# A change to a kernel

A Trainium2 kernel in Tile. Each change is traced through the code before it is run; then its result is given, and at the end why.

## The inputs

From the reference program:

~~~python
D_MODEL = 1024
BATCH = 1
SEQ = 512
DEPTH = 1
HEAD_DIM = 64
DSA_HEADS = 8
DIFF_HEADS = 4
DIFF_DIM = 64
IDX_HEADS = 8
IDX_DIM = 64
TOPK_MAX = 256
D_FF = 4 * D_MODEL
ROPE_THETA = 10000.0
EPS = 1e-6
Q_BLOCK = 128
NEG = -1e30
DSA_W = DSA_HEADS * HEAD_DIM
DIFF_W = DIFF_HEADS * 2 * DIFF_DIM
MIX_W = DSA_W + DIFF_W
IN_SIZES = (DSA_W, DSA_W, DSA_W,
            IDX_HEADS * IDX_DIM, IDX_DIM, IDX_HEADS,
            DIFF_W, DIFF_W, DIFF_W)
IN_COLS = int(sum(IN_SIZES))
SPLIT_POINTS = tuple(int(v) for v in np.cumsum(IN_SIZES)[:-1])
f32 = jnp.float32
N_HEADS_ATTN = 8
N_KV_HEADS = 2
HEAD_DIM_ATTN = 64
ATTN_GROUP = N_HEADS_ATTN // N_KV_HEADS
WINDOW = 128
ATTN_BLOCK = WINDOW
N_REL_BUCKETS = 32
REL_MAX_DISTANCE = 128
N_HEADS_MLSTM = 4
HEAD_DIM_MLSTM = 128
MLSTM_CHUNK = 64
CONV_WIDTH = 5
ATTN_Q_W = N_HEADS_ATTN * HEAD_DIM_ATTN
ATTN_KV_W = N_KV_HEADS * HEAD_DIM_ATTN
MLSTM_W = N_HEADS_MLSTM * HEAD_DIM_MLSTM
MLSTM_GATE_W = 2 * 2 * N_HEADS_MLSTM
def setup_inputs(seed=0):
    out = dict(first_inputs(seed))
    for name, value in second_inputs(seed + 1).items():
        if name != "x":
            out[name + "_2"] = value
    return out
def setup_inputs(seed=0):
    import zlib
    import numpy as np
    out = dict(_drawn_inputs(seed))
    spreads = {}
    factors = {'g_post_mix': 2.721,
     'g_pre_mlp': 2.857,
     'g_post_mlp': 2.903,
     'lambda_q1': 8.0,
     'norm1_g_2': 8.0,
     'attn_q_gain_2': 8.0,
     'attn_k_gain_2': 8.0,
     'attn_sink_2': 8.0,
     'rel_bias_table_2': 2.926,
     'mlstm_conv_b_2': 64.0,
     'mlstm_out_gain_2': 8.0,
     'merge_b_2': 8.0,
     'norm2_g_2': 4.714,
     'b_router_group_2': 5.27,
     'b_router_expert_2': 7.163}
    for name, (base, spread) in spreads.items():
        noise = np.random.default_rng([zlib.crc32(name.encode()), seed]).standard_normal(out[name].shape)
        drawn = base * np.exp(spread * noise) if base else spread * noise
        out[name] = __import__('jax').numpy.asarray(drawn.astype(out[name].dtype))
    for name, factor in factors.items():
        out[name] = (out[name] * factor).astype(out[name].dtype)
    return out
~~~

## The kernel

This version passes the check below. Parts that the changes do not touch are left out, as marked.

~~~python
import math
from contextlib import ExitStack
import numpy as np
import concourse.bass as bass
import concourse.tile as tile
from concourse import mybir
F32 = mybir.dt.float32
F32R = mybir.dt.float32r
BF16 = mybir.dt.bfloat16
I32 = mybir.dt.int32
U32 = mybir.dt.uint32
AF = mybir.ActivationFunctionType
ALU = mybir.AluOpType
AX = mybir.AxisListType
PSUM = bass.MemoryType.PSUM
DRAM = bass.MemoryType.DRAM
P = 128
S = 512
NT = S // P
D = 1024
KD = D // P
# ... lines 22 to 76 left out
def tile_kernel(tc, I, out, dbg=None, stop=None):
# ... lines 78 to 80 left out
    const = root.enter_context(tc.tile_pool(name="const", bufs=1))
    small = root.enter_context(tc.tile_pool(name="small", bufs=4))
    wpool = tc.alloc_tile_pool(name="wpool", bufs=1)
    apool = tc.alloc_tile_pool(name="apool", bufs=1)
    hpool = tc.alloc_tile_pool(name="hpool", bufs=1, side="right")
    PS = {"pool": None, "lay": None}
    ident = const.tile([P, 128], F32, name="ident")
# ... lines 88 to 93 left out
    def uid():
        ctr[0] += 1
        return ctr[0]
    def psum_layout(**lay):
# ... lines 98 to 100 left out
        if lay:
            PS["pool"] = tc.alloc_tile_pool(name=f"ps{uid()}", bufs=1, space=PSUM, reuse_waits="tile")
# ... lines 103 to 106 left out
        nc.tensor.matmul(ps, ah, bh, start=first, stop=False)
        nc.tensor.matmul(ps, ah, bl, start=False, stop=False)
        nc.tensor.matmul(ps, al, bh, start=False, stop=last)
    def split(hi, lo, src, scale=None, lo_eng=nc.vector):
        if scale is None:
            nc.scalar.activation(hi, src, AF.Copy)
            return lo_eng.tensor_tensor(lo, src, hi.bitcast(F32), op=ALU.subtract)
        nc.scalar.activation(hi, src, AF.Copy, scale=scale)
        return nc.vector.scalar_tensor_tensor(lo, src, scale, hi.bitcast(F32), op0=ALU.mult, op1=ALU.subtract)
    WK = 2
    NRAW, NWS = 3, 12
    wload, lo_engine = [None], [nc.vector]
# ... lines 119 to 126 left out
        pool, tag, bufs = to
# ... lines 128 to 135 left out
    def lin_tok(A, w2d, cols, evac, KT=KD, r0=0, W=None):
        n = sum(c[1] for c in cols)
        W = W or weights(w2d, r0, KT, cols)
# ... lines 139 to 149 left out
    def lin_T(A, w2d, cols, evac, KT=KD, halves=None, W=None):
        nf = sum(c[1] for c in cols) // P
        W = W or weights(w2d, 0, KT, cols)
        def blk(ps, f, c0, c1, ks=range(KT)):
# ... lines 154 to 160 left out
        if halves:
            pss = [bank(tag) for tag in halves]
# ... lines 163 to 187 left out
    def run(*gens):
        for g in gens:
            for _ in g:
                pass
# ... lines 192 to 195 left out
        live = [[g, n, 0] for g, n in gens]
# ... lines 197 to 210 left out
    def transpose4(src, nblk=4):
        ps = bank("t")
# ... lines 213 to 229 left out
    def norm_to_A(xt, grow, t):
# ... lines 231 to 235 left out
        ss = small.tile([P, 1], F32, tag="ss", name=f"ss{uid()}")
        nc.vector.tensor_tensor(ss, s2[:, 0:1], s2[:, 1:2], op=ALU.add)
        rs = rstd(ss, 1, 1.0 / D)
        for c in range(2):
            cl = slice(c * 512, (c + 1) * 512)
# ... lines 241 to 253 left out
        if dbg is not None and name in dbg:
# ... lines 255 to 260 left out
    hp = nrm.enter_context(tc.tile_pool(name="nrm1", bufs=1))
    gv = hpool.tile([P, D], F32, tag="h", bufs=2, name="gv")[0:KD, 0:P]
# ... lines 263 to 267 left out
    for t in range(NT):
        xt.append(hp.tile([P, D], F32, name=f"xt{t}"))
# ... lines 270 to 276 left out
    for t in range(NT):
        for half in range(2):
            ps = transpose4(xt[t][:, half * 512:(half + 1) * 512])
            for j in range(4):
                k = half * 4 + j
                split(Ah[:, k, t * P:(t + 1) * P], Al[:, k, t * P:(t + 1) * P], ps[:, j * P:(j + 1) * P],
                      scale=gx[:, k:k + 1])
    for t in range(NT):
        h = hpool.tile([P, D], F32, tag="h", bufs=2, name=f"h{uid()}")
        ss = small.tile([P, 1], F32, tag="ss", name=f"ss{uid()}")
# ... lines 287 to 293 left out
    ap1 = att.enter_context(tc.tile_pool(name="att1", bufs=1, reuse_waits="tile"))
# ... lines 295 to 324 left out
    apA = spa.enter_context(tc.tile_pool(name="sparse", bufs=1, reuse_waits="tile"))
# ... lines 326 to 335 left out
        nc.vector.tensor_tensor(dst, t1, t2, op=ALU.add)
# ... lines 337 to 342 left out
    def ev_idx0(t, ps):
# ... lines 344 to 349 left out
        def post():
            tp = transpose4(r[:, 256:384], 1)
            cl = slice(t * P, (t + 1) * P)
# ... lines 353 to 358 left out
    def ev_rope(dst):
        def ev(t, ps):
            r = a2("r")
            rope(r.rearrange("p (h d) -> p h d", d=64), ps, t, 8)
            def post():
                tp = transpose4(r)
# ... lines 365 to 398 left out
    def softmax_scores(q, k, b, mask, scale, accum=None):
        n = (b + 1) * P
        ps = bank("s")
# ... lines 402 to 410 left out
        ps = transpose4(p, b + 1)
# ... lines 412 to 414 left out
    def pipeline(items, *stages):
        st = {}
        for i in range(len(items) + len(stages) - 1):
# ... lines 418 to 420 left out
            yield
    mt = {}
    oaT = big(apA, "oaT")
    def a_qk(it, _):
# ... lines 425 to 431 left out
    def a_pv(it, pT):
# ... lines 433 to 439 left out
        if h % 4 == 3:
            rc = small.tile([P, 4], F32, tag="rc4", name=f"rca{uid()}")
# ... lines 442 to 446 left out
        if h == 7:
            ps = transpose4(mt["a"])
            nc.scalar.activation(oaT[:, :, b * P:(b + 1) * P], ps.rearrange("p (j t) -> p j t", t=P), AF.Copy)
# ... lines 450 to 452 left out
    def d_qk(it, _):
# ... lines 454 to 456 left out
        acc = small.tile([P, 2], F32, tag="acc", bufs=8, name=f"acc{uid()}")
        p = [softmax_scores(qdT[o:o + 64, h, b * P:(b + 1) * P], kdT[o:o + 64, h, :n], b, mask, 0.125,
                            acc[:, k:k + 1]) for k, o in enumerate((0, 64))]
        rc = small.tile([P, 2], F32, tag="rc", bufs=8, name=f"rc{uid()}")
        nc.vector.reciprocal(rc, acc)
        nc.vector.tensor_scalar(rc[:, 1:2], rc[:, 1:2], nlam, None, op0=ALU.mult)
        nc.scalar.activation(p[1][:, :n], p[1][:, :n], AF.Copy, scale=rc[:, 1:2])
        nc.vector.scalar_tensor_tensor(p[0][:, :n], p[0][:, :n], rc[:, 0:1], p[1][:, :n], op0=ALU.mult, op1=ALU.add)
        return p[0]
    def d_pv(it, pT):
# ... lines 467 to 475 left out
        ss = small.tile([P, 4], F32, tag="ss4", name=f"ssd{b}")
        m = a2("mt")
        for h in range(4):
            nc.scalar.activation(m[:, h * P:(h + 1) * P], o_ps[:, h * P:(h + 1) * P], AF.Square,
                                 accum_out=ss[:, h:h + 1])
        rs = rstd(ss, 4, 1.0 / 128)
# ... lines 482 to 484 left out
        ps = transpose4(m)
        split(mixh[:, 4:8, b * P:(b + 1) * P], mixl[:, 4:8, b * P:(b + 1) * P],
              ps.rearrange("p (j t) -> p j t", t=P))
        blocks[0] += 1
    y = yq.tile([P, NT, D], F32, tag="y", name="y")
    w_out = I["w_out"][0]
    w_up = I["w_up"][0]
    def out_a(c):
        return lin_tok(A, w_out, [(c * 512, 512)],
                       lambda t, ps: nc.scalar.activation(y[:, t, c * 512:(c + 1) * 512], ps, AF.Copy), KT=4)
    bh = lambda nh: [(b, h) for b in range(NT) for h in range(nh)]
    run(lin_tok(A, w_in, cols_i, ev_idx0, W=per_row(us)), lin_tok(A, w_in, [(O_QI + 256, 256)], ev_idx1),
        lin_tok(A, w_in, [(O_QA, 512)], ev_rope(qaT)))
    weave((chain(lin_tok(A, w_in, [(O_KA, 512)], ev_rope(kaT)),
                 lin_tok(A, w_in, [(O_VA, 512)], lambda t, ps: nc.scalar.activation(
                     va[:, t, :, 0:64], ps.rearrange("p (h d) -> p h d", d=64), AF.Copy, scale=rx[:, t:t + 1]))), 16),
          (chain(scores(), best(1)), 40))
    weave((chain(lin_tok(A, w_in, [(O_VD, 512)], lambda t, ps: nc.scalar.activation(
                     vd[:, t, :], ps, AF.Copy, scale=rx[:, t:t + 1])),
# ... lines 504 to 507 left out
    for c in range(4):
        split(mixh[:, c, :], mixl[:, c, :], oaT[:, c, :])
    spa.close()
    xp = tc.alloc_tile_pool(name="xp", bufs=1, side="right", reuse_waits="tile")
    x1 = xp.tile([P, NT, D], F32, name="x1")
    for t in range(NT):
        nc.sync.dma_start(x1[:, t, :], x_in[t * P:(t + 1) * P, :])
    nrm = ExitStack()
    hp = nrm.enter_context(tc.tile_pool(name="nrm2", bufs=1, side="right", reuse_waits="tile"))
    g_post = load_row(hp, I["g_post_mix"], D, bufs=1)
    g_pre2 = load_row(hp, I["g_pre_mlp"], D, tag="grow2", bufs=1)
    def add_normed(t, y0, y1, st, g, gn):
        ss = small.tile([P, 1], F32, tag="ss", name=f"ss{uid()}")
        nc.vector.tensor_tensor(ss, st[:, 0, t:t + 1], st[:, 1, t:t + 1], op=ALU.add)
        rs = rstd(ss, 1, 1.0 / D)
        for c, (src, dst) in enumerate((y0, y1)):
            cl = slice(c * 512, (c + 1) * 512)
            nc.vector.scalar_tensor_tensor(dst, src, rs, g[:, cl], op0=ALU.mult, op1=ALU.mult)
            eng = nc.vector if c else nc.gpsimd
            eng.tensor_tensor(x1[:, t, cl], x1[:, t, cl], dst, op=ALU.add)
        norm_to_A(x1[:, t, :], gn, t)
    up0 = []
    def out_d():
        st = small.tile([P, 2, NT], F32, tag="st", bufs=2, name="st_mix")
        W = [per_row([wunit(w_out, 512 + u * WK * P, [(c * 512, 512)], *([(hp, "wx", 4)] if c else []))
# ... lines 533 to 536 left out
        for t in range(NT):
            while blocks[0] <= t:
                yield
            for c in range(2):
                ps = bank("mm")
                for k in range(4):
                    mm3(ps, mixh[:, 4 + k, t * P:(t + 1) * P], mixl[:, 4 + k, t * P:(t + 1) * P],
                        W[c][k][0], W[c][k][1], k == 0, k == 3)
# ... lines 545 to 548 left out
                yield
# ... lines 550 to 565 left out
    yq.release()
    mlp = ExitStack()
    up = mlp.enter_context(tc.tile_pool(name="mlp", bufs=1, reuse_waits="tile"))
    hp = up
    uT = up.tile([P, DFF // P, S], F32, name="uT")
    y = up.tile([P, NT, 512], F32, name="y2")
    def ev_up(c):
        def ev(f, ps):
            u = uT[:, c * 4 + f, :]
            nc.scalar.activation(u, ps, AF.Relu)
            nc.vector.tensor_tensor(u, u, u, op=ALU.mult)
        return ev
    dram = root.enter_context(tc.tile_pool(name="dram", bufs=1, space=DRAM))
    y_d = dram.tile([2 * S, D], F32, name="y_d")
    def clear_y(pool):
        zero = pool.tile([P, D], F32, name=f"zero{uid()}")
        nc.gpsimd.memset(zero, 0.0)
        for t in range(NT):
# ... lines 584 to 592 stand in the diff
            psum_layout(mm=5, t=3)
        else:
            run(lin_T(A, w_up, [(c * 512, 512)], ev_up(c)))
    g_post = load_row(up, I["g_post_mlp"], D, bufs=1)
    g_pre2 = load_row(up, I["norm1_g_2"], D, tag="grow2", bufs=1)
    def split_u(s, t0, t1):
        k = s % 2 * 4
        split(Ah[:, k:k + 4, t0:t1], Al[:, k:k + 4, t0:t1], uT[:, s * 4:s * 4 + 4, t0:t1])
    def lin_down(c, evac):
        cols = [(c * 512, 512)]
        ns = DFF // 512
        pss = [bank("mm") for _ in range(NT)]
        def step(t, s, W):
            for k in range(4):
                j = s % 2 * 4 + k
                mm3(pss[t], Ah[:, j, t * P:(t + 1) * P], Al[:, j, t * P:(t + 1) * P], W[k][0], W[k][1],
                    s == 0 and k == 0, s == ns - 1 and k == 3)
        for s in range(ns - 2):
            W = weights(w_down, s * 512, 4, cols)
# ... lines 612 to 616 left out
            for t in range(NT):
                step(t, s, W)
        W = weights(w_down, (ns - 2) * 512, 8, cols)
        split_u(ns - 2, 0, S)
        split_u(ns - 1, 0, S)
        for t in range(NT):
            step(t, ns - 2, W[0:4])
            tick()
            step(t, ns - 1, W[4:8])
            tick()
            evac(t, pss[t])
    st = small.tile([P, 2, NT], F32, tag="st", bufs=2, name="st_mlp")
    def ev0(t, ps):
        j = up.tile([P, 512], F32, tag="y1t", bufs=2, name=f"jk{uid()}")
        nc.scalar.activation(j, ps, AF.Square, accum_out=st[:, 0, t:t + 1])
        nc.vector.tensor_copy(y[:, t, :], ps)
    def ev1(t, ps):
        y1 = up.tile([P, 512], F32, tag="y1t", bufs=2, name=f"y1t{uid()}")
        nc.scalar.activation(y1, ps, AF.Square, accum_out=st[:, 1, t:t + 1])
# ... lines 636 to 638 left out
    dump("x1", x1)
    x1_d = dram.tile([S, D], F32, name="x1_d")
    for t in range(NT):
        nc.sync.dma_start(x1_d[t * P:(t + 1) * P, :], x1[:, t, :])
# ... lines 643 to 658 left out
    tp2 = att.enter_context(tc.tile_pool(name="tmp2", bufs=1, reuse_waits="tile"))
    ap2 = att.enter_context(tc.tile_pool(name="att2", bufs=1, reuse_waits="tile"))
    def a2(nm):
        return tp2.tile([P, 512], F32, tag="a2", bufs=7, name=f"{nm}{uid()}")
    gq = tc.alloc_tile_pool(name="gq", bufs=1, side="right", reuse_waits="tile")
# ... lines 664 to 669 left out
    for i, nm in enumerate(("attn_q_gain_2", "attn_k_gain_2")):
        for k in range(2):
            nc.sync.dma_start(vrow[64 + i:65 + i, k * 64:(k + 1) * 64], I[nm])
    ps = bank("t")
    nc.tensor.transpose(ps[:, 0:74], vrow, ident[0:74, 0:74])
# ... lines 675 to 687 left out
    ps = bank("t")
# ... lines 689 to 703 left out
    gv = gq.tile([P, NT, 2, 65], F32, name="gv")
    nc.gpsimd.memset(gv[:, :, :, 64:65], 1.0)
    def ev_gq(t, ps):
        r = a2("gq")
        nc.scalar.activation(r, ps, AF.Square)
        ss = small.tile([P, 8], F32, tag="ss8", name=f"ss8{uid()}")
        nc.vector.tensor_reduce(ss, r.rearrange("p (h d) -> p h d", d=64), axis=AX.X, op=ALU.add)
        rs = rstd(ss, 8, 1.0 / 64)
        nc.vector.tensor_tensor(r.rearrange("p (h d) -> p h d", d=64), ps.rearrange("p (h d) -> p h d", d=64),
                                rs[:, :, None].to_broadcast([P, 8, 64]), op=ALU.mult)
        for i in range(2):
            stack_heads(gqs[:, i * 4:i * 4 + 4], tp2.tile([P, 4, P], F32R, tag="a2", bufs=7, name=f"hl{uid()}"),
                        r[:, i * 256:(i + 1) * 256], t, eye)
    def ev_gkv(t, ps):
        r = a2("gk")
        nc.scalar.activation(gv[:, t, :, 0:64], ps[:, 128:256].rearrange("p (h d) -> p h d", d=64), AF.Copy)
        nc.scalar.activation(r[:, 0:128], ps[:, 0:128], AF.Square)
        ss = small.tile([P, 8], F32, tag="ss8", name=f"ss8{uid()}")
        nc.vector.tensor_reduce(ss[:, 0:2], r[:, 0:128].rearrange("p (h d) -> p h d", d=64), axis=AX.X, op=ALU.add)
        rs = rstd(ss[:, 0:2], 2, 1.0 / 64)
# ... lines 724 to 727 left out
        def post():
            tp = transpose4(r, 2)
            cl = slice(t * P, (t + 1) * P)
            split(gkh[:, :, cl], gkl[:, :, cl], tp[:, 0:256].rearrange("p (j t) -> p j t", t=P),
                  scale=vecs[:, 65:66])
        later(post)
    run(lin_tok(A, w_in2, [(0, 512)], ev_gq))
    run(lin_tok(A, w_in2, [(512, 256)], ev_gkv))
# ... lines 736 to 779 left out
    nc.scalar.activation(fl(e_), fl(e_), AF.Exp, scale=-1.0)
# ... lines 781 to 798 left out
    B = [g32(f"B{i}") for i in range(4)]
# ... lines 800 to 862 left out
    def g_qk(it, _):
# ... lines 864 to 873 left out
        ps = bank("s")
# ... lines 875 to 881 left out
        nc.scalar.activation(sm[:, :w], sm[:, :w], AF.Exp, scale=-1.0, bias=nb)
        return sm, k0, k1, w
    def g_tr(it, r):
        sm, k0, k1, w = r
        tp = transpose4(sm, k1 - k0 + 1)
        pT = a2("gpT")
        if it[1] % 2:
            nc.vector.tensor_copy(pT[:, :w], tp[:, :w])
        else:
            nc.scalar.activation(pT[:, :w], tp[:, :w], AF.Copy)
        return pT, k0, k1
    def g_pv(it, r):
# ... lines 894 to 899 left out
        for kb in range(k0, k1 + 1):
            nc.tensor.matmul(o_ps[:, n, 0:65], pT[:, (kb - k0) * P:(kb - k0 + 1) * P], gv[:, kb, h // 4, :],
# ... lines 902 to 904 left out
        es = small.tile([P, NT], F32, tag="es", name=f"es{h}")
        nc.scalar.activation(es, gs["nb", h], AF.Exp, bias=sink[:, h:h + 1])
        rc = small.tile([P, NT], F32, tag="rc4", name=f"rcg{h}")
# ... lines 908 to 914 left out
        if h % 2 == 1:
            tp = transpose4(gs["mt"])
            nc.scalar.activation(yaT[:, h // 2, :], tp, AF.Copy)
    flush()
    weave((chain(lin_T(A, w_in2, [(768, 512)], ev_conv(mq, 0)),
                 lin_T(A, w_in2, [(1280, 512)], ev_conv(mk, 4)),
                 lin_tok(A, w_in2, [(1792, 512)], lambda t, ps: nc.scalar.activation(
                     mv[:, t, :, 0:128], ps.rearrange("p (h d) -> p h d", d=128), AF.Copy))), 24),
# ... lines 923 to 931 left out
    def m_weights(h, r):
        for d in range(2):
            rp = bank("t")
            for T in range(NT):
                k = T if d == 0 else NT - 1 - T
                nc.tensor.transpose(rp[:, T * P:(T + 1) * P], mu[:, d, k, h:h + 1].to_broadcast([P, P]), ident)
# ... lines 938 to 941 left out
            for Sb in range(NT):
                kS = Sb if d == 0 else NT - 1 - Sb
                for T in (range(Sb, NT) if d == 0 else range(Sb + 1)):
                    src = rd if T == Sb else rp
                    nc.scalar.activation(w[:, wo(d, Sb, T):wo(d, Sb, T) + P], src[:, T * P:(T + 1) * P], AF.Exp,
                                         scale=-1.0, bias=B[abs(T - Sb)][:, d, kS, h:h + 1])
            r.append(w)
            yield
    def m_scores(h, wt):
        for Sb in range(NT):
# ... lines 952 to 958 left out
            yield
    def m_values(h, wt):
        hh = a2("hh")
        ss = small.tile([P, NT], F32, tag="ss4", name=f"ssm{h}")
        mt = a2("mmt")
        for T in range(NT):
            num = bank("o").rearrange("p (d c) -> p d c", d=2)
            for d in range(2):
                srcs = list(range(T + 1)) if d == 0 else list(range(T, NT))
# ... lines 968 to 970 left out
            rc = small.tile([P, 2], F32, tag="rc", bufs=8, name=f"rcm{uid()}")
# ... lines 972 to 977 left out
            nc.scalar.activation(mt[:, T * P:(T + 1) * P], hT, AF.Square, accum_out=ss[:, T:T + 1])
            yield
        rs = rstd(ss, NT, 1.0 / 128)
# ... lines 981 to 983 left out
        tp = transpose4(mt)
        nc.scalar.activation(ymT[:, h, :], tp, AF.Copy)
    def mlstm():
        wts = [[] for _ in range(4)]
        yield from m_weights(0, wts[0])
        for h in range(4):
            yield from m_scores(h, wts[h])
            if h < 3:
                yield from m_weights(h + 1, wts[h + 1])
            yield from m_values(h, wts[h])
    gate_d = dram.tile([16, P, S], F32, name="gate_d")
    def ev_gate(q):
        def ev(f, ps):
            g = wtp.tile([P, S], F32, tag="gt", bufs=3, name=f"gt{q}{f}")
            nc.scalar.activation(g, ps, AF.Tanh, scale=0.5, bias=mb(q * 4 + f))
# ... lines 999 to 1012 left out
    xp = tc.alloc_tile_pool(name="xp2", bufs=1, side="right", reuse_waits="tile")
    x2 = xp.tile([P, NT, D], F32, name="x2")
    for t in range(NT):
        nc.sync.dma_start(x2[:, t, :], x1_d[t * P:(t + 1) * P, :])
# ... lines 1017 to 1025 left out
    yml = br.tile([P, 4, S], F32R, name="yml")
    split(yah, yal, yaT)
    split(ymh, yml, ymT)
    uh, ul = Ah, Al
    for c in range(2):
        g1 = gate[:, c * 4:c * 4 + 4, :]
        g2 = gate[:, 8 + c * 4:12 + c * 4, :]
        def ev_a(f, ps):
            nc.vector.scalar_tensor_tensor(g1[:, f, :], g1[:, f, :], 1.0, ps, op0=ALU.add, op1=ALU.mult)
        def ev_m(f, ps):
            nc.vector.scalar_tensor_tensor(g2[:, f, :], g2[:, f, :], 1.0, ps, op0=ALU.add, op1=ALU.mult)
            nc.vector.tensor_tensor(g1[:, f, :], g1[:, f, :], g2[:, f, :], op=ALU.add)
            split(uh[:, c * 4 + f, :], ul[:, c * 4 + f, :], g1[:, f, :], scale=0.5)
        run(lin_T((yah, yal), I["w_branch_attn_2"][0], [(c * 512, 512)], ev_a, KT=4))
        run(lin_T((ymh, yml), I["w_branch_mlstm_2"][0], [(c * 512, 512)], ev_m, KT=4))
    br.release()
    yp.release()
    NE = 32
# ... lines 1044 to 1050 stand in the diff
    rt1 = tc.alloc_tile_pool(name="rt1", bufs=1, reuse_waits="tile")
    wr = rt1.tile([P, KD, 36], F32, name="wr")
    nc.sync.dma_start(wr[:, :, 0:4], I["w_router_group_2"][0].rearrange("(k p) g -> p k g", p=P))
    nc.sync.dma_start(wr[:, :, 4:36], I["w_router_expert_2"][0].rearrange("(k p) g -> p k g", p=P))
    nc.vector.tensor_tensor(wr, wr, gcol[:, :, None].to_broadcast([P, KD, 36]), op=ALU.mult)
    rb = rt1.tile([P, 36], F32, name="rb")
    nc.sync.dma_start(rb[:, 0:4], row_bcast(I["b_router_group_2"], 0, 4))
    nc.sync.dma_start(rb[:, 4:36], row_bcast(I["b_router_expert_2"], 0, 32))
    g_n2 = load_row(rt1, I["norm2_g_2"], D, bufs=1)
    LG = rtp.tile([P, NT, 36], F32, name="LG")
    h_d = dram.tile([S, D], F32, name="h_d")
    s2 = rt1.tile([P, NT, 2], F32, name="s2")
    def ev_o(c):
        def ev(t, ps):
            xc = x2[:, t, c * 512:(c + 1) * 512]
            nc.vector.tensor_tensor(xc, xc, ps, op=ALU.add)
            nc.scalar.activation(ps, xc, AF.Square, accum_out=s2[:, t, c:c + 1])
            hT = rt1.tile([P, 4, P], F32, tag="hT", bufs=2, name=f"hT2_{t}{c}")
# ... lines 1069 to 1077 left out
            def post():
                tp = transpose4(xc)
                nc.scalar.activation(hT.rearrange("p j t -> p (j t)"), tp, AF.Copy)
# ... lines 1081 to 1084 left out
            ss = small.tile([P, 1], F32, tag="ss", name=f"ss{uid()}")
            nc.vector.tensor_tensor(ss, s2[:, t, 0:1], s2[:, t, 1:2], op=ALU.add)
            rs[t] = rstd(ss, 1, 1.0 / D)
            h = rt1.tile([P, D], F32, tag="h", bufs=2, name=f"h2_{t}")
            for c_ in range(2):
                cl = slice(c_ * 512, (c_ + 1) * 512)
                nc.vector.scalar_tensor_tensor(h[:, cl], x2[:, t, cl], rs[t], g_n2[:, cl], op0=ALU.mult, op1=ALU.mult)
            nc.gpsimd.dma_start(h_d[t * P:(t + 1) * P, :], h)
        return ev
    rs = {}
    run(lin_tok(A, I["w_out_2"][0], [(0, 512)], ev_o(0)))
    run(lin_tok(A, I["w_out_2"][0], [(512, 512)], ev_o(1)))
    flush()
    dump("x2", x2)
    if stop == "x2":
        for q in (rt1, apool, wpool, rawp, rtp, xp):
            q.release()
        psum_layout()
        root.close()
        return
    rt1.release()
    apool.release()
    wpool.release()
    mo = ExitStack()
# ... lines 1109 to 1115 stand in the diff
        pool, tag, bufs = (rawp, "near", NEAR) if q < NEAR else (mp, "far", RING - NEAR)
# ... lines 1117 to 1135 stand in the diff
    ready += [fetch(plan.pop(0)) for _ in range(RING - NEAR)]
    def unit():
        if not ready:
            ready.append(fetch(plan.pop(0)))
        return ready.pop(0)
    def rt(nm, shape, dt=F32):
        return rtp.tile([P] + list(shape), dt, name=nm)
    iota = rt("iota", [128])
    nc.sync.dma_start(iota, cst[:, C_IOTA:C_IOTA + 128])
    io64 = rt("io64", [128])
    nc.sync.dma_start(io64, cst[:, C_IO64:C_IO64 + 128])
    hp_ = rt("half", [1])
    nc.sync.dma_start(hp_, cst[:, C_HALF:C_HALF + 1])
    ltb = rt("ltb", [128], BF16)
    oneb = rt("oneb", [128], BF16)
    recw = rt("recw", [2 * NT, NE])
    ltf = recw.rearrange("p q e -> p (q e)")[:, 0:128]
    nc.sync.dma_start(ltf, cst[:, C_LT:C_LT + 128])
    nc.vector.tensor_copy(ltb, ltf)
    nc.vector.memset(oneb, 1.0)
    tokc = rt("tokc", [8])
    nc.sync.dma_start(tokc, cst[:, C_TOK:C_TOK + 8])
    g4 = LG[:, :, 0:4]
    gm = rt("gm", [NT])
    nc.vector.tensor_reduce(gm, g4, axis=AX.X, op=ALU.max)
    gmb = gm[:, :, None].to_broadcast([P, NT, 4])
    oh4 = rt("oh4", [NT, 4])
    nc.vector.tensor_tensor(oh4, g4, gmb, op=ALU.is_equal)
    nc.vector.scalar_tensor_tensor(oh4, oh4, -1000.0, iota[:, None, 0:4].to_broadcast([P, NT, 4]),
                                   op0=ALU.mult, op1=ALU.add)
    gix = rt("gix", [NT])
    nc.vector.tensor_reduce(gix, oh4, axis=AX.X, op=ALU.min)
    nc.vector.tensor_tensor(oh4, oh4, gix[:, :, None].to_broadcast([P, NT, 4]), op=ALU.is_equal)
    esel = rt("esel", [NT, 8, 4])
    nc.vector.tensor_tensor(esel, LG[:, :, 4:36].rearrange("p t (g j) -> p t j g", g=4),
                            oh4[:, :, None, :].to_broadcast([P, NT, 8, 4]), op=ALU.mult)
    ein = rt("ein", [NT, 8])
    nc.vector.tensor_reduce(ein, esel, axis=AX.X, op=ALU.add)
    v8 = rt("v8", [NT, 8])
    i8 = rt("i8", [NT, 8], U32)
# ... lines 1176 to 1178 left out
    eid = rt("eid", [NT, 2])
# ... lines 1180 to 1182 left out
    ohe = rt("ohe", [2 * NT, NE])
    nc.vector.tensor_tensor(ohe, iota[:, None, 0:NE].to_broadcast([P, 2 * NT, NE]),
                            eid.rearrange("p t j -> p (t j)")[:, :, None].to_broadcast([P, 2 * NT, NE]),
                            op=ALU.is_equal)
    ohs = rt("ohs", [NT, NE], BF16)
# ... lines 1188 to 1190 left out
    for t in range(NT + 1):
        dst = pps[:, t * NE:(t + 1) * NE]
        for u in range(t):
            nc.tensor.matmul(dst, oneb, ohs[:, u, :], start=u == 0, stop=t == NT and u == NT - 1)
        if t < NT:
            nc.tensor.matmul(dst, ltb, ohs[:, t, :], start=t == 0, stop=True)
    prod = recw
    for t in range(NT):
        nc.vector.tensor_tensor(prod[:, 2 * t:2 * t + 2, :], ohe[:, 2 * t:2 * t + 2, :],
                                pps[:, None, t * NE:(t + 1) * NE].to_broadcast([P, 2, NE]), op=ALU.mult)
    pj = rt("pj", [2 * NT])
    nc.vector.tensor_reduce(pj, prod, axis=AX.X, op=ALU.add)
    rec = rt("rec", [2 * NT, NE], F32R)
    nc.vector.tensor_tensor(rec, ohe, tokc[:, :, None].to_broadcast([P, 2 * NT, NE]), op=ALU.mult)
    wgt = rt("wgt", [NT, 2])
    cmaxi = rt("cmaxi", [1], I32)
    cnti = rt("cnti", [NE], I32)
    def weigh():
        nc.vector.tensor_copy(cnti, pps[:, NT * NE:(NT + 1) * NE])
        gex = rt("gex", [NT, 4])
        nc.vector.tensor_tensor(gex, g4, gmb, op=ALU.subtract)
        nc.scalar.activation(gex, gex, AF.Exp)
        pg = rt("pg", [NT])
        nc.vector.tensor_reduce(pg, gex, axis=AX.X, op=ALU.add)
        nc.vector.reciprocal(pg, pg)
        e2 = rt("e2", [NT])
        nc.vector.tensor_tensor(e2, v8[:, :, 1], v8[:, :, 0], op=ALU.subtract)
        nc.scalar.activation(e2, e2, AF.Exp)
        den = rt("den", [NT])
# ... lines 1220 to 1223 left out
        cmax = rt("cmax", [1])
        nc.vector.tensor_reduce(cmax, pps[:, NT * NE:(NT + 1) * NE], axis=AX.X, op=ALU.max)
        nc.vector.tensor_copy(cmaxi, cmax)
        nc.vector.tensor_tensor(recw, ohe, wgt.rearrange("p t j -> p (t j)")[:, :, None].to_broadcast(
            [P, 2 * NT, NE]), op=ALU.mult)
    def onehots(ohp, base, io):
        oh = []
        for q in range(2 * NT):
            oh.append(ohp[:, q, :])
            nc.vector.tensor_scalar(oh[q], io, float(base), pj[:, q:q + 1], op0=ALU.add, op1=ALU.is_equal)
        return oh
    def slot_rows(pool, ps, oh, nm):
        for q in range(2 * NT):
            nc.tensor.matmul(ps, oh[q], rec[:, q], start=q == 0, stop=q == 2 * NT - 1)
        orf = pool.tile([P, NE], F32, name=f"orf{nm}")
        nc.vector.tensor_scalar(orf, ps, 0.0, 100001.0, op0=ALU.is_equal, op1=ALU.mult)
        nc.vector.scalar_tensor_tensor(orf, ps, -1.0, orf, op0=ALU.add, op1=ALU.add)
        ori = pool.tile([P, NE], I32, name=f"ori{nm}")
        nc.vector.tensor_copy(ori, orf)
        tki = pool.tile([P, NE], I32, name=f"tki{nm}")
        last = nc.vector.tensor_scalar(tki, ori, 1, None, op0=ALU.arith_shift_right)
        return orf, ori, tki, last
    def slot_weights(pool, ps, oh, nm):
        wsl = pool.tile([P, NE], F32, name=f"wsl{nm}")
        for q in range(2 * NT):
            nc.tensor.matmul(ps, oh[q].bitcast(F32), recw[:, q], start=q == 0, stop=q == 2 * NT - 1)
        nc.vector.tensor_copy(wsl, ps)
        return wsl
# ... lines 1252 to 1258 stand in the diff
        orf, _, tki, _ = slot_rows(rtp, tps_[:, blk * NE:(blk + 1) * NE], oh, f"m{blk}")
        g_, last = by_halves(f"gi{blk}", tki)
        if blk == 0:
            routed = last
            tail_ = tc.issue_after(last.ins)
# ... lines 1264 to 1287 stand in the diff
    def tr_bank(nm):
        return tr_ps.tile([P, 512], F32, tag="tr", name=f"{nm}{uid()}")
    def expert_x(xs, blk=""):
        xv = xs.rearrange("s (p j) -> s j p", j=4)
        tp = tr_bank("xt")
        for j in range(4):
            nc.tensor.transpose(tp[:, j * P:(j + 1) * P], xv[:, j, :], ident)
# ... lines 1295 to 1317 stand in the diff
        for k in range(4):
# ... lines 1319 to 1357 stand in the diff
        with tc.issue_after(first.ins):
            for i in (1, 2):
                xsb.append(mp.tile([P, 512], F32, name=f"xs{i}"))
                nc.gpsimd.memset(xsb[i], 0.0)
                gather(xsb[i], gi_[0][:, seq[i]:seq[i] + 1])
            for i in range(2):
                nc.gpsimd.memset(x1b[i], 0.0)
# ... lines 1365 to 1427 stand in the diff
    ovs = ExitStack()
    op = ovs.enter_context(tc.tile_pool(name="ov", bufs=1, reuse_waits="tile"))
    ops = ovs.enter_context(tc.tile_pool(name="ov_ps", bufs=1, space=PSUM))
    tb_i = dram.tile([2, NE, P], I32, name="tb_i")
    tb_w = dram.tile([NE, P], F32, name="tb_w")
    def overflow(blk):
        tb = ops.tile([P, 512], F32, tag="tr", name=f"tb{blk}")
        oh = onehots(op.tile([P, 2 * NT, P], F32R, tag="ohp", name=f"ohp{blk}"), blk * P, iota)
        _, orr, tk, _ = slot_rows(op, tb[:, 0:NE], oh, f"o{blk}")
        ws_ = slot_weights(op, tb[:, NE:2 * NE], oh, f"o{blk}")
        nc.sync.dma_start(tb_i[0].rearrange("e p -> p e"), tk)
        nc.sync.dma_start(tb_i[1].rearrange("e p -> p e"), orr)
        nc.sync.dma_start(tb_w.rearrange("e p -> p e"), ws_)
        with tc.For_i(0, NE, 1) as i:
            idx = op.tile([P, 2], I32, tag="idx", name=f"idx{blk}")
            wv = op.tile([P, 1], F32, tag="wv", name=f"wv{blk}")
            for k in range(2):
                nc.sync.dma_start(idx[:, k:k + 1], tb_i[k][bass.ds(i, 1), :].rearrange("o p -> p o"))
            nc.sync.dma_start(wv, tb_w[bass.ds(i, 1), :].rearrange("o p -> p o"))
            xs = op.tile([P, D], F32, tag="xs", name=f"oxs{blk}")
            nc.vector.memset(xs, 0.0)
            gather(xs, idx[:, 0:1], h_d[:, :])
            xT = op.tile([P, KD, P], F32, tag="xT", name=f"oxT{blk}")
            xv = xs.rearrange("s (p j) -> s j p", j=KD)
            for half in range(2):
                tp = ops.tile([P, 512], F32, tag="tr", name=f"otp{blk}{half}")
                for j in range(4):
                    nc.tensor.transpose(tp[:, j * P:(j + 1) * P], xv[:, half * 4 + j, :], ident)
                nc.vector.tensor_copy(xT[:, half * 4:half * 4 + 4, :].rearrange("p j s -> p (j s)"), tp)
            gu = []
            for nm, w_ in (("g", wg_d), ("u", wu_d)):
                w = op.tile([P, KD, 512], F32, tag="w" + nm, name=f"ow{nm}{blk}")
                nc.sync.dma_start(w, w_[bass.ds(i, 1)].rearrange("o (p j) f -> p (o j) f", j=KD))
                ps = ops.tile([P, 512], F32, tag="p" + nm, name=f"op{nm}{blk}")
                for j in range(KD):
                    nc.tensor.matmul(ps, xT[:, j, :], w[:, j, :], start=j == 0, stop=j == KD - 1)
                gu.append(ps)
            a_ = op.tile([P, 512], F32, tag="act", name=f"oact{blk}")
            nc.scalar.activation(a_, gu[0], AF.Silu)
            nc.vector.tensor_tensor(a_, a_, gu[1], op=ALU.mult)
            tp = ops.tile([P, 512], F32, tag="tr", name=f"oat{blk}")
            av = a_.rearrange("s (p j) -> s j p", j=4)
            for j in range(4):
                nc.tensor.transpose(tp[:, j * P:(j + 1) * P], av[:, j, :], ident)
            aT = op.tile([P, 4, P], F32, tag="aT", name=f"oaT{blk}")
            nc.vector.tensor_copy(aT.rearrange("p j s -> p (j s)"), tp)
            w = op.tile([P, 4, D], F32, tag="wd", name=f"owd{blk}")
            nc.sync.dma_start(w, wd_d[bass.ds(i, 1)].rearrange("o (p j) d -> p (o j) d", j=4))
            ys = op.tile([P, D], F32, tag="ys", name=f"oys{blk}")
            for dh in range(2):
                ps = ops.tile([P, 512], F32, tag=f"py{dh}", name=f"opy{blk}{dh}")
                for j in range(4):
                    nc.tensor.matmul(ps, aT[:, j, :], w[:, j, dh * 512:(dh + 1) * 512], start=j == 0, stop=j == 3)
                nc.scalar.activation(ys[:, dh * 512:(dh + 1) * 512], ps, AF.Copy, scale=wv)
            scatter(ys, idx[:, 1:2], y_d[:, :])
    most = nc.values_load(cmaxi[0:1, 0:1], min_val=0, max_val=S)
    with tc.If(most > P):
        clear_y(op)
        overflow(1)
        with tc.If(most > 2 * P):
            overflow(2)
            with tc.If(most > 3 * P):
                overflow(3)
        for t in range(NT):
            yt = op.tile([P, 2048], F32, tag="yt", bufs=2, name=f"yt{uid()}")
            nc.sync.dma_start(yt, y_d[2 * t * P:2 * (t + 1) * P, :].rearrange("(p j) d -> p (j d)", j=2))
            for k in range(2):
                nc.vector.tensor_tensor(x2[:, t, :], x2[:, t, :], yt[:, k * D:(k + 1) * D], op=ALU.add)
            nc.sync.dma_start(out[0, t * P:(t + 1) * P, :], x2[:, t, :])
# ... lines 1497 to 1506 left out
def kernel(**inputs):
# ... lines 1508 to 1511 left out
    for name in _INS:
        a = np.ascontiguousarray(inputs[name])
        arrays[f"in_{name}_dram"] = a
        args[name] = nc.dram_tensor(f"in_{name}_dram", a.shape, mybir.dt.from_np(a.dtype), kind="ExternalInput").ap()
    c = constants()
    arrays["in_cst_dram"] = c
    args["cst"] = nc.dram_tensor("in_cst_dram", c.shape, F32, kind="ExternalInput").ap()
    out = nc.dram_tensor("out_0_dram", (1, S, D), F32, kind="ExternalOutput").ap()
# ... lines 1520 to 1523 left out
~~~

## The check

Each version is built for the chip and then run in the instruction-level simulator with its race detector on. The run must end, and the outputs must be finite and agree with the reference within bounds. A version can fail by a data race, a semaphore race, a deadlock, NaN or inf, wrong values, a read of memory that it has not written, or a refusal by the build. The simulator fills memory that was never written with NaN and refuses most reads of bytes that still belong to an earlier tile. Tile gives a tile its slot at its first write; tiles of one tag take their slots in the order in which the code first writes them, while other ready work may be reordered; a deadlock over slots is found when the kernel is built. The race detector takes semaphore waits and drains, with what follows from them, as order. Queue order serves between TensorE's matmuls and transposes, except in the row-tile case below; on another engine it does not order a compute instruction's write after an earlier compute instruction's read, whatever the distance. It also counts as data races, when nothing orders them, two engines on one PSUM bank and 32-partition quadrant, reads included; two matmuls from different row tiles of one tiling mode into one bank and quadrant; and two Pool instructions in which different Q7 cores both read or both write the same 16 partitions, the cores being counted from each operand's start partition. A wait on an engine's compute instruction covers its earlier compute instructions. Most reads of SBUF or PSUM bytes last written under another tensor's name are refused, padding included.

## Change 1, to the kernel above

~~~diff
--- before.py
+++ after.py
@@ -584,9 +584,6 @@
             nc.sync.dma_start(y_d[2 * t * P:2 * (t + 1) * P, :].rearrange("(p j) d -> p j d", j=2),
                               zero[:, None, :].to_broadcast([P, 2, D]))
     for c in range(DFF // 512):
-        if c == 4:
-            with tc.issue_after(wload[0].ins):
-                clear_y(up)
         if c == 0:
             run(lin_T(A, w_up, [(0, 512)], ev_up(0), halves="ssoo", W=per_row(up0)))
             flush()
@@ -1044,7 +1041,6 @@
     SLOTS = 64
     NEAR = 4
     RING = 9
-    DIRECT = 2
     rtp = tc.alloc_tile_pool(name="rt", bufs=1, side="right", reuse_waits="tile")
     rawp = tc.alloc_tile_pool(name="rawp", bufs=1, side="right", reuse_waits="tile")
     psum_layout(mm=4, t=3, s=1)
@@ -1109,7 +1105,6 @@
     mp = mo.enter_context(tc.tile_pool(name="moe", bufs=1, reuse_waits="tile"))
     wg_d, wu_d, wd_d = I["w_expert_gate_2"][0], I["w_expert_up_2"][0], I["w_expert_down_2"][0]
     nf = [0]
-    loads = []
     def fetch(srcs):
         q = nf[0] % RING
         nf[0] += 1
@@ -1117,19 +1112,18 @@
         raw = pool.tile([P, 4096], F32, tag=tag, bufs=bufs, name=f"mr{uid()}")
         for i, src in enumerate(srcs):
             dst = raw[:, i * 2048:(i + 1) * 2048]
-            loads.append(nc.sync.dma_start(dst if len(src.shape) == 2 else dst.rearrange("p (c d) -> p c d", c=2), src))
+            nc.sync.dma_start(dst if len(src.shape) == 2 else dst.rearrange("p (c d) -> p c d", c=2), src)
         return raw
     def src_gu(e, h):
         return [w_[e].rearrange("(h p j) f -> h p (j f)", h=2, j=4)[h] for w_ in (wg_d, wu_d)]
     def src_d(e):
         return [wd_d[e].rearrange("(h c p) d -> h p c d", h=2, c=2)[h] for h in range(2)]
-    seq = list(range(NE))[::-1]
+    seq = [(e + NE // 2) % NE for e in range(NE)]
     plan = []
     for i in range(NE + 1):
-        if i < NE:
-            plan += [src_gu(seq[i], 0), src_gu(seq[i], 1)]
-        if i:
-            plan.append(src_d(seq[i - 1]))
+        gu_ = [src_gu(seq[i], 0), src_gu(seq[i], 1)] if i < NE else []
+        dn_ = [src_d(seq[i - 1])] if i else []
+        plan += dn_ + gu_ if i == NE - 1 else gu_ + dn_
     ready = [fetch(plan.pop(0)) for _ in range(NEAR)]
     xsb = [mp.tile([P, 512], F32, name="xs0")]
     nc.gpsimd.memset(xsb[0], 0.0)
@@ -1252,7 +1246,7 @@
     def by_halves(nm, rows):
         r = rt(nm, [NE], I32)
         return r, nc.vector.tensor_scalar(r, rows, 2.0, hp_[:, 0:1], op0=ALU.mult, op1=ALU.add)
-    gi_, si_, wsl, tkf = [], [], [], []
+    gi_, wsl, tok = [], [], []
     tps_ = bank("t")
     for blk in range(2):
         oh = onehots(mp.tile([P, 2 * NT, P], F32R, tag="ohp", bufs=1, name=f"ohp{blk}"), blk * SLOTS, io64)
@@ -1264,24 +1258,27 @@
             tail_.__enter__()
             weigh()
         gi_.append(g_)
-        tkf.append(tki)
-        si_.append(by_halves(f"si{blk}", orf)[0])
+        tok.append(rt(f"tok{blk}", [NE]))
+        nc.vector.tensor_copy(tok[blk], tki)
         wsl.append(slot_weights(rtp, tps_[:, (2 + blk) * NE:(3 + blk) * NE], oh, f"m{blk}"))
+    io512 = rt("io512", [S])
+    for t in range(NT):
+        nc.vector.tensor_scalar(io512[:, t * P:(t + 1) * P], iota, float(t * P), None, op0=ALU.add)
     tail_.__exit__(None, None, None)
     psum_layout()
     ps_moe = ExitStack()
     gu_ps = ps_moe.enter_context(tc.tile_pool(name="gu_ps", bufs=2, space=PSUM))
-    yy_ps = ps_moe.enter_context(tc.tile_pool(name="yy_ps", bufs=2, space=PSUM))
-    b1_ps = ps_moe.enter_context(tc.tile_pool(name="b1_ps", bufs=2, space=PSUM))
+    yy_ps = ps_moe.enter_context(tc.tile_pool(name="yy_ps", bufs=1, space=PSUM))
+    b1_ps = ps_moe.enter_context(tc.tile_pool(name="b1_ps", bufs=1, space=PSUM))
     tr_ps = ps_moe.enter_context(tc.tile_pool(name="tr_ps", bufs=2, space=PSUM))
+    dr_ps = ps_moe.enter_context(tc.tile_pool(name="dr_ps", bufs=2, space=PSUM))
     h_h = h_d.rearrange("s (h d) -> (s h) d", h=2)
-    y_h = y_d.rearrange("s (h d) -> (s h) d", h=2)
     def gather(xs, idx, src=h_h):
         n = src.shape[0]
         return nc.gpsimd.indirect_dma_start(out=xs, out_offset=None, in_=src,
                                      in_offset=bass.IndirectOffsetOnAxis(ap=idx, axis=0),
                                      bounds_check=n - 1, oob_is_err=False)
-    def scatter(ys, idx, dst=y_h):
+    def scatter(ys, idx, dst):
         n = dst.shape[0]
         nc.gpsimd.indirect_dma_start(out=dst, out_offset=bass.IndirectOffsetOnAxis(ap=idx, axis=0),
                                      in_=ys, in_offset=None, bounds_check=n - 1, oob_is_err=False)
@@ -1295,23 +1292,41 @@
         xT = mp.tile([P, 4, P], F32, tag=f"xT{blk}", bufs=1 if blk else 2, name=f"xT{blk}{uid()}")
         nc.vector.tensor_copy(xT.rearrange("p j s -> p (j s)"), tp)
         return xT
-    def gu_half(ps, xT, W, h, q):
+    def gu_half(ps, xT, W, h, q, between=None):
         wv = W.rearrange("p (w j f) -> p w j f", w=2, j=4)
         for j in range(4):
             for c in range(4):
                 nc.tensor.matmul(ps[c * 32:(c + 1) * 32, 0:256].rearrange("s (w f) -> s w f", w=2),
                                  xT[:, j, h * 64 + q * 32:h * 64 + (q + 1) * 32], wv[:, :, j, c * P:(c + 1) * P],
                                  start=h == 0 and j == 0, stop=h == 1 and j == 3)
+            if between and j % 2:
+                next(between, None)
+    def gu_half64(ps, xT, W, h):
+        wv = W.rearrange("p (w j f) -> p w j f", w=2, j=4)
+        for j in range(4):
+            for c in range(2):
+                nc.tensor.matmul(ps[c * 64:(c + 1) * 64, :].rearrange("s (w f) -> s w f", w=2),
+                                 xT[:, j, h * 64:(h + 1) * 64], wv[:, :, j, c * 256:(c + 1) * 256],
+                                 start=h == 0 and j == 0, stop=h == 1 and j == 3)
     def expert_act(a_, ps):
-        nc.scalar.activation(a_, ps[:, 0:P], AF.Silu)
-        nc.vector.tensor_tensor(a_, a_, ps[:, P:2 * P], op=ALU.mult)
-    def expert_aT(acts, blk=""):
+        n = a_.shape[-1]
+        nc.scalar.activation(a_, ps[:, 0:n], AF.Silu)
+        nc.vector.tensor_tensor(a_, a_, ps[:, n:2 * n], op=ALU.mult)
+    def expert_aT(acts):
         tp = tr_bank("at")
         for q in range(2):
             nc.tensor.transpose(tp[:, q * P:(q + 1) * P], acts[q], ident)
-        aT = mp.tile([P, 4, 64], F32, tag=f"aT{blk}", bufs=1 if blk else 2, name=f"aT{blk}{uid()}")
-        nc.scalar.activation(aT.rearrange("p c (q s) -> p c q s", q=2),
-                             tp[:, 0:256].rearrange("p (q c s) -> p c q s", q=2, c=4), AF.Copy)
+        aT = mp.tile([P, 4, 64], F32, tag="aT", bufs=2, name=f"aT{uid()}")
+        nc.scalar.activation(aT.rearrange("p k (q s) -> p k q s", q=2),
+                             tp[:, 0:256].rearrange("p (q k s) -> p k q s", q=2, k=4), AF.Copy)
+        return aT
+    def expert_aT64(a_):
+        tp = tr_bank("at")
+        for b in range(2):
+            nc.tensor.transpose(tp[:, b * P:(b + 1) * P], a_[:, b * P:(b + 1) * P], ident)
+        aT = mp.tile([P, 4, 64], F32, tag="aT1", bufs=1, name=f"aT1{uid()}")
+        nc.scalar.activation(aT.rearrange("p (c b) s -> p b c s", b=2),
+                             tp[:, 0:256].rearrange("p (b c s) -> p b c s", b=2, c=2), AF.Copy)
         return aT
     def expert_down(ps, aT, W):
         wv = W.rearrange("p (k d) -> p k d", k=4)
@@ -1319,39 +1334,29 @@
             for c in range(2):
                 nc.tensor.matmul(ps[c * 64:(c + 1) * 64, :], aT[:, k, :], wv[:, k, c * 512:(c + 1) * 512],
                                  start=k == 0, stop=k == 3)
-    direct, own = [], []
-    def owners(e):
-        o = owned[:, len(own) * S:(len(own) + 1) * S]
-        tf = small.tile([P, 1], F32, tag="ss", name=f"tkf{e}")
-        nc.vector.tensor_copy(tf, tkf[0][:, e:e + 1])
+    owned = mp.tile([P, 2, S], F32R, tag="ohp", bufs=1, name="owned")
+    def expert_y(e, ps, blk):
+        own = owned[:, blk, :]
+        nc.vector.tensor_scalar(own, io512, tok[blk][:, e:e + 1], None, op0=ALU.is_equal)
+        w_ = wsl[blk][:, e:e + 1]
+        yh = mp.tile([P, 512], F32R, tag="yh", bufs=2, name=f"yh{uid()}")
+        yl = mp.tile([P, 512], F32R, tag="yl", bufs=2, name=f"yl{uid()}")
+        split(yh, yl, ps, scale=w_)
+        return own, yh, yl
+    def add_y(y_, last=False):
+        own, yh, yl = y_
         for t in range(NT):
-            nc.vector.tensor_scalar(o[:, t * P:(t + 1) * P], iota, float(t * P), tf, op0=ALU.add, op1=ALU.is_equal)
-        own.append(o)
-    def expert_y(e, ps, blk, to_y_d):
-        ys = mp.tile([P, 512], F32, tag="ys", bufs=4, name=f"ys{uid()}")
-        nc.scalar.activation(ys, ps, AF.Copy, scale=wsl[blk][:, e:e + 1])
-        if to_y_d:
-            scatter(ys, si_[blk][:, e:e + 1])
-        else:
-            direct.append(ys)
-    def add_y(t):
-        yt = rawp.tile([P, 4096], F32, tag="near", bufs=NEAR, name=f"yt{uid()}")[:, 0:2048]
-        with tc.issue_after(loads[-1].ins):
-            nc.sync.dma_start(yt, y_d[2 * t * P:2 * (t + 1) * P, :].rearrange("(p j) d -> p (j d)", j=2))
-        for cl, eng in ((slice(0, 640), nc.vector), (slice(640, D), nc.gpsimd)):
-            for k in range(2):
-                eng.tensor_tensor(x2[:, t, cl], x2[:, t, cl], yt[:, k * D:(k + 1) * D][:, cl], op=ALU.add)
-    def add_direct(t):
-        pss = [tr_bank("dr") for _ in range(2)]
-        for i in range(DIRECT):
+            pss = [dr_ps.tile([P, 512], F32, tag="dr", name=f"dr{uid()}") for _ in range(2)]
+            for k, part in enumerate((yh, yl)):
+                for h in range(2):
+                    hs = slice(h * 64, (h + 1) * 64)
+                    nc.tensor.matmul(pss[h], own[hs, t * P:(t + 1) * P], part[hs, :], start=k == 0, stop=k == 1)
             for h in range(2):
-                hs = slice(h * 64, (h + 1) * 64)
-                nc.tensor.matmul(pss[h], own[i][hs, t * P:(t + 1) * P], direct[i][hs, :],
-                                 start=i == 0, stop=i == DIRECT - 1)
-        for h in range(2):
-            cl = slice(h * 512, (h + 1) * 512)
-            nc.vector.tensor_tensor(x2[:, t, cl], x2[:, t, cl], pss[h], op=ALU.add)
-        nc.sync.dma_start(out[0, t * P:(t + 1) * P, :], x2[:, t, :])
+                cl = slice(h * 512, (h + 1) * 512)
+                nc.vector.tensor_tensor(x2[:, t, cl], x2[:, t, cl], pss[h], op=ALU.add)
+            if last:
+                nc.sync.dma_start(out[0, t * P:(t + 1) * P, :], x2[:, t, :])
+            yield
     x1b = [mp.tile([P, 512], F32, name=f"xb{i}") for i in range(2)]
     with tc.issue_after(routed.ins):
         first = gather(xsb[0], gi_[0][:, seq[0]:seq[0] + 1])
@@ -1365,63 +1370,63 @@
                 gather(x1b[i], gi_[1][:, seq[i]:seq[i] + 1])
         xT = expert_x(xsb[0])
     gather(xsb[0], gi_[0][:, seq[3]:seq[3] + 1])
-    acts = [[mp.tile([P, P], F32, name=f"act{q}{i}") for q in range(4)] for i in range(2)]
+    acts = [[mp.tile([P, P], F32, name=f"act{q}{i}") for q in range(2)] for i in range(2)]
+    act1 = [mp.tile([P, 256], F32, name=f"act1{i}") for i in range(2)]
     for a_ in acts:
-        for q in (1, 2, 3):
-            nc.gpsimd.memset(a_[q], 0.0)
-    cnt = {}
+        nc.gpsimd.memset(a_[1], 0.0)
+    cnt, ys = {}, {}
+    def down(j):
+        W = unit()
+        ps = yy_ps.tile([P, 512], F32, tag="yy", name=f"yy{j}")
+        expert_down(ps, aT, W)
+        ys[j] = expert_y(seq[j], ps, 0)
+        with tc.If(cnt[j] > SLOTS):
+            aT1 = expert_aT64(act1[j % 2])
+            ps1 = b1_ps.tile([P, 512], F32, tag="b1", name=f"yv{j}")
+            expert_down(ps1, aT1, W)
+            run(add_y(expert_y(seq[j], ps1, 1)))
     for i in range(NE + 1):
-        e = seq[i] if i < NE else None
-        f = seq[i - 1] if i else None
-        if i < NE:
-            cnt[i] = nc.values_load(cnti[0:1, e:e + 1], min_val=0, max_val=S)
-            W = [unit()]
-            ps = gu_ps.tile([P, 512], F32, tag="gu", name=f"gu{e}")
-            gu_half(ps, xT, W[0], 0, 0)
-        if i:
-            aT = expert_aT(acts[(i - 1) % 2][0:2])
-        if i < NE:
-            x0 = xT
-            if i + 1 < NE:
-                xT = expert_x(xsb[(i + 1) % 3])
-                if i + 4 <= NE - 1:
-                    gather(xsb[(i + 1) % 3], gi_[0][:, seq[i + 4]:seq[i + 4] + 1])
-            W.append(unit())
-            gu_half(ps, x0, W[1], 1, 0)
-            a_ = acts[i % 2]
-            expert_act(a_[0], ps)
-            def more(x_, q):
-                ps1 = b1_ps.tile([P, 512], F32, tag="b1", name=f"g{q}v{e}")
-                for h in range(2):
-                    gu_half(ps1, x_, W[h], h, q % 2)
-                expert_act(a_[q], ps1)
-            with tc.If(cnt[i] > 32):
-                more(x0, 1)
-                with tc.If(cnt[i] > SLOTS):
-                    x1 = expert_x(x1b[i % 2], "1")
-                    more(x1, 2)
-                    with tc.If(cnt[i] > 96):
-                        more(x1, 3)
-            if i + 2 < NE:
-                gather(x1b[i % 2], gi_[1][:, seq[i + 2]:seq[i + 2] + 1])
-        if i:
-            W = unit()
-            ps = yy_ps.tile([P, 512], F32, tag="yy", name=f"yy{f}")
-            expert_down(ps, aT, W)
-            expert_y(f, ps, 0, i - 1 < NE - DIRECT)
-            with tc.If(cnt[i - 1] > SLOTS):
-                aT1 = expert_aT(acts[(i - 1) % 2][2:4], "1")
-                ps1 = b1_ps.tile([P, 512], F32, tag="b1", name=f"yv{f}")
-                expert_down(ps1, aT1, W)
-                expert_y(f, ps1, 1, True)
-        if i == NE - DIRECT - 1:
-            owned = mp.tile([P, DIRECT * S], F32, tag="ohp", bufs=1, name="owned")
-            for k in range(NE - DIRECT, NE):
-                owners(seq[k])
-    for t in range(NT):
-        add_y(t)
-    for t in range(NT):
-        add_direct(t)
+        if i == NE:
+            run(add_y(ys.pop(i - 2)))
+        if i >= NE - 1:
+            aT = expert_aT(acts[(i - 1) % 2])
+            down(i - 1)
+        if i == NE:
+            break
+        e = seq[i]
+        cnt[i] = nc.values_load(cnti[0:1, e:e + 1], min_val=0, max_val=S)
+        adds = add_y(ys.pop(i - 2)) if i > 1 else iter(())
+        W = [unit()]
+        a_ = acts[i % 2]
+        ps = gu_ps.tile([P, 512], F32, tag="gu", name=f"gu{e}")
+        gu_half(ps, xT, W[0], 0, 0, adds)
+        ps1 = b1_ps.tile([P, 512], F32, tag="b1", name=f"gv{e}")
+        with tc.If(cnt[i] > 32):
+            gu_half(ps1, xT, W[0], 0, 1)
+        if 0 < i < NE - 1:
+            aT = expert_aT(acts[(i - 1) % 2])
+        x0 = xT
+        if i + 1 < NE:
+            xT = expert_x(xsb[(i + 1) % 3])
+            if i + 4 <= NE - 1:
+                gather(xsb[(i + 1) % 3], gi_[0][:, seq[i + 4]:seq[i + 4] + 1])
+        W.append(unit())
+        gu_half(ps, x0, W[1], 1, 0, adds)
+        expert_act(a_[0], ps)
+        with tc.If(cnt[i] > 32):
+            gu_half(ps1, x0, W[1], 1, 1)
+            expert_act(a_[1], ps1)
+        with tc.If(cnt[i] > SLOTS):
+            x1 = expert_x(x1b[i % 2], "1")
+            ps2 = b1_ps.tile([P, 512], F32, tag="b1", name=f"gw{e}")
+            for h in range(2):
+                gu_half64(ps2, x1, W[h], h)
+            expert_act(act1[i % 2], ps2)
+        if i + 2 < NE:
+            gather(x1b[i % 2], gi_[1][:, seq[i + 2]:seq[i + 2] + 1])
+        if 0 < i < NE - 1:
+            down(i - 1)
+    run(add_y(ys.pop(NE - 1), last=True))
     mo.close()
     rawp.release()
     ps_moe.close()
~~~

### Trace

1. Hunks in order.
 (a) The `clear_y(up)` call in the up-projection loop goes.
 (b) `DIRECT` goes.
 (c) `loads` goes.
 (d) `seq` becomes `(e + 16) % 32`. For i == 31 the plan gives `dn_ + gu_`.
 (e) `si_` and `tkf` go. `tok` (F32 copies of `tki`) and `io512` [P, 512] arrive.
 (f) PSUM pools become gu 2, yy 1, b1 1, tr 2, dr 2. `y_h` goes.
 (g) `gu_half` gains `between`. `gu_half64`, the n-wide `expert_act` and `expert_aT64` are new.
 (h) `owned` is [P, 2, S] F32R under tag "ohp", bufs=1. `expert_y` writes `own`, `yh`, `yl`. `add_y` becomes a generator over the dr banks that adds into `x2`.
 (i) `acts` has 2x2 tiles and `act1` has two. `down(j)` is new, and the loop is reordered.

2. PSUM count: 2+1+1+2+2 = 8 banks of one [P, 512] F32 tile each. The space holds exactly 8, and `psum_layout()` is called before these pools open. It fits.

3. SBUF growth: `ys` (4 x 2 KiB) is replaced by `yh` and `yl` (2 x 2 KiB each), which is equal. `acts` was 8 x 512 B; now it is 4 x 512 B plus 2 x 1 KiB, equal again. `owned` is 1024 words, the size of `ohp` [8, 128]. The new space is `io512`, 2 KiB, with `tok` offsetting `si`. The total cannot be formed from the printed lines.

4. Who clears `y_d` now? Its only readers are the `yt` loads inside `with tc.If(most > P)`, and that block begins with `clear_y(op)`. The main path no longer reads or scatters there. The removal leaves no unwritten read.

5. Does the plan match the units taken? At i = 0 the plan gives gu, gu and the loop takes two units. At i = 1 it gives gu, gu, dn, and the loop takes W[0], W[1], then `down(0)` takes one. At i = 31 it gives dn, gu, gu, and `down(30)` is called first. At i = 32 it gives dn, and `down(31)` takes it. All agree.

6. New layouts. In `gu_half64`, output column w*256+f at partition c*64+s holds feature c*256+f, with weights sliced `c*256:(c+1)*256`. `expert_aT64` transposes column block b, giving tp[p, b*128+c*64+s], and stores it at k = 2c+b, so feature = 128k+p. `src_d` lays its rows as h*256+c*128+p, so k = 2h+c. They match. The starts at partitions 0 and 64 are legal column tiles.

7. Is `ps1` safe across two Ifs on one b1 bank? Trip i writes gv in the first If, and reads it in `expert_act(a_[1], ps1)`. gw is first written after that, and yv only in `down(i-1)` after gw's read. At i = 31, `down(30)` comes before gv. No b1 tile needs a slot while a still unread earlier one holds it. Each quadrant's first matmul has start set, and the second half continues it, both under `cnt[i] > 32`.

8. Operands: `tensor_scalar(own, io512, tok..., is_equal)` reads SBUF F32 with a [P, 1] scalar. `io512` has all four 128-column parts written from `iota`. `split` reads one PSUM tensor per instruction. The add matmuls pair F32R `own` with F32R `yh` or `yl`. h = 0 uses rows 0-63 into `pss[0]` and h = 1 rows 64-127 into `pss[1]`, two banks, so the two row tiles do not share one. A later t reuses a dr bank only after the vector add has read it.

9. Unused slots: `slot_rows` adds 100001 before the shift, so the token is about 50000 and matches nothing in `io512`. Block-1 acts are written in full before use under the same count, and `acts[*][1]` is cleared by memset. No NaN source is seen.

10. Does the generator finish each trip? `gu_half` calls `next` at j = 1 and 3, and is called twice with `adds`: four nexts, covering t = 0..3. `iter(())` is a truthy object, and `next(..., None)` is harmless there.

11. Does each `add_y` read the `own` of its own expert? `own = owned[:, blk, :]` is a view of a single block-0 buffer, not a fresh tile. `down(j)` rewrites it through `expert_y(seq[j], ps, 0)`.
 Trip 2: `adds` takes ys[0] and all four nexts run. Then `down(1)` at the end of the trip rewrites the buffer. Correct.
 Trip 30: adds for 28, then `down(29)` writes `own` with the tokens of seq[29] = 13. Correct.
 Trip 31: `if i >= NE - 1` runs first: `aT = expert_aT(acts[0])`, then `down(30)`. That writes `owned[:, 0, :]` with the tokens of seq[30] = 14. Only afterwards comes `adds = add_y(ys.pop(29))`, whose matmuls run inside the two `gu_half` calls.
 They read `own`, now expert 14's one-hots, with the `yh` and `yl` of expert 13.

12. Could anything save this? `yh` and `yl` have bufs=2, so the values of 29 survive beside those of 30. The one-hot has no second buffer: `blk` is the only index. Creating the generator earlier would capture nothing either, since only the view is stored. The tile dependencies keep program order, which is write by `down(30)`, then read by adds of 29. So the order is fixed and there is no race, but the contents are wrong. Expert 13's block-0 outputs are added to the tokens of expert 14's slots, and expert 13's own tokens get nothing.

13. Trip 32: `run(add_y(ys.pop(30)))` precedes `down(31)`, so 30 is right. `run(add_y(ys.pop(NE - 1), last=True))` uses 31's `own`, also right. Block 1 runs at once inside its If, with `owned[:, 1, :]`. Only index 29 is misplaced.

14. Weighing: the misplaced one-hot is met on every schedule and leaves finite values. It is harmless if expert 13 holds no tokens in its slots, or if the bound is very loose. Neither is shown in the printed lines. Slots, banks, layouts and races show no earlier failure. The forecast is wrong values, in rows of `out` belonging to the tokens of experts 13 and 14.

Verdict before the run: it gives wrong values (chance of passing: 6 in 100).

### Result

The version deadlocked.

~~~text
DeadlockException: Deadlock detected!
Tile mr1766_10424 (needed by I-10425, InstDMACopy from kernel.py::1115) is waiting for a slot of tag 'near' of pool 'rawp' (bufs=4); all of that tag's slots are held by mr1693_9534, mr1694_9537, mr1695_9540, mr1696_9543.
Tile act10_9788 (needed by I-9888, BassTileConditionalBlock from kernel.py::1419) is waiting for a slot of tag 'act10' (without tag= or offset=, a tile's tag is its name) of pool 'moe' (bufs=1); all of that tag's slots are held by act10_9785.
Tile mr1804_10748 (needed by I-10749, InstDMACopy from kernel.py::1115) is waiting for a slot of tag 'far' of pool 'moe' (bufs=5); all of that tag's slots are held by mr1697_9548, mr1698_9551, mr1699_9554, mr1700_9557, mr1701_9560.
If the tiles on a line above must be live at the same time, raise bufs= for their tag or give some of them another tag.
  line 1525, in kernel: with tile.TileContext(nc) as tc:
~~~

## Why change 1 failed

Another version passed the same check. Against the failing version:

~~~diff
--- before.py
+++ after.py
@@ -1316,7 +1316,7 @@
         tp = tr_bank("at")
         for q in range(2):
             nc.tensor.transpose(tp[:, q * P:(q + 1) * P], acts[q], ident)
-        aT = mp.tile([P, 4, 64], F32, tag="aT", bufs=2, name=f"aT{uid()}")
+        aT = mp.tile([P, 4, 64], F32, tag="aT", bufs=1, name=f"aT{uid()}")
         nc.scalar.activation(aT.rearrange("p k (q s) -> p k q s", q=2),
                              tp[:, 0:256].rearrange("p (q k s) -> p k q s", q=2, k=4), AF.Copy)
         return aT
@@ -1371,7 +1371,7 @@
         xT = expert_x(xsb[0])
     gather(xsb[0], gi_[0][:, seq[3]:seq[3] + 1])
     acts = [[mp.tile([P, P], F32, name=f"act{q}{i}") for q in range(2)] for i in range(2)]
-    act1 = [mp.tile([P, 256], F32, name=f"act1{i}") for i in range(2)]
+    act1 = [mp.tile([P, 256], F32, name=f"actm{i}") for i in range(2)]
     for a_ in acts:
         nc.gpsimd.memset(a_[1], 0.0)
     cnt, ys = {}, {}
@@ -1386,16 +1386,15 @@
             expert_down(ps1, aT1, W)
             run(add_y(expert_y(seq[j], ps1, 1)))
     for i in range(NE + 1):
-        if i == NE:
+        if i >= NE - 1:
             run(add_y(ys.pop(i - 2)))
-        if i >= NE - 1:
             aT = expert_aT(acts[(i - 1) % 2])
             down(i - 1)
         if i == NE:
             break
         e = seq[i]
         cnt[i] = nc.values_load(cnti[0:1, e:e + 1], min_val=0, max_val=S)
-        adds = add_y(ys.pop(i - 2)) if i > 1 else iter(())
+        adds = add_y(ys.pop(i - 2)) if 1 < i < NE - 1 else iter(())
         W = [unit()]
         a_ = acts[i % 2]
         ps = gu_ps.tile([P, 512], F32, tag="gu", name=f"gu{e}")
~~~

A tile without `tag=` or `offset=` takes its name as its tag. `acts` uses `name=f"act{q}{i}"`, giving act00, act10, act01, act11. The added `act1` uses `name=f"act1{i}"`, giving act10 and act11 again. Pool `moe` has bufs=1, so `acts[0][1]` and `act1[0]` share one slot, as do `acts[1][1]` and `act1[1]`.

The memset writes `acts[0][1]` first, so act10_9785 takes the slot. It stays in use through every even trip, down to the `expert_aT` of trip 31. But `act1[0]`, act10_9788, is first written in trip 0, by `expert_act(act1[i % 2], ps2)` inside `with tc.If(cnt[i] > SLOTS)`. The block cannot be ordered until the slot is free, and the slot is freed only by later trips. The message names this pair and a `BassTileConditionalBlock`. The waits on `near` and `far` are likely consequences: later weight loads need raw tiles that the stalled trips never consume.

The rename to `actm{i}` makes four plus two distinct tags and cures the cycle. The other two hunks do not touch it. The rule is in the message and in the Tile description (default tags, shared slots), the names in the code.

On a chip. The build stops while the instructions are being ordered, so no program exists and nothing reaches a chip.

The trace in hindsight. Step 1 noted that `acts` has 2x2 tiles and `act1` has two, and step 3 counted them as "4 x 512 B plus 2 x 1 KiB", assuming six separate slots. Neither expanded the two f-strings; q=1, i=0 in `act{q}{i}` gives the same text as i=0 in `act1{i}`. By tag, at the largest tile's size, the sum is 2 x 512 B plus 2 x 1 KiB, 3 KiB and not 4. Step 14's claim that slots show no earlier failure is therefore false: a slot cycle stops the build before any value exists.

Steps 11 and 12 found a second fault, which the code supports but no run shows (not run): `down(30)` rewrites `owned[:, 0, :]` before the adds of index 29. The passing version does not have it. There `run(add_y(ys.pop(i - 2)))` precedes `down(i - 1)` in trips 31 and 32, and trip 31's `adds` is empty.

Step 12's use of bufs=2 is incomplete, and its conclusion that only the contents are wrong does not follow. In trip 31 `down(30)` also writes a block-1 `yh` and `yl` inside its If, while the pairs of 29 and of 30 are both still to be read. That is three live tiles of a tag with two slots. The adds of 29 cannot move ahead of the If, since both update `x2` and the If comes first in the code. By the code this is a second slot cycle (not run), which the same reordering in the passing version removes.

To carry over. When a change adds untagged tiles with formatted names to a bufs=1 pool, write out every name beside those of the existing tiles. Two equal names share one slot, and if the first tile is still used after the second must be written, and that use cannot be reordered ahead of the write, the build deadlocks.
